# A change to a kernel

A Trainium2 kernel in raw Bass. Each change is traced through the code before it is run; then its result is given, and at the end why.

## The inputs

From the reference program:

~~~python
D_MODEL = 1024
BATCH = 1
SEQ = 512
DEPTH = 1
DEC_BATCH = 1
DEC_SEQ = 1024
PAST_LEN = 128
MIX_DIM = D_MODEL
POOL_WINDOWS = (2, 4, 8, 16)
N_POOL_GROUPS = len(POOL_WINDOWS)
POOL_DIM = MIX_DIM // 2
POOL_GROUP_DIM = POOL_DIM // N_POOL_GROUPS
N_HEADS = 8
QK_NOPE_DIM = 64
QK_ROPE_DIM = 32
V_HEAD_DIM = 64
ATTN_DIM = N_HEADS * V_HEAD_DIM
Q_LORA_RANK = 384
KV_LORA_RANK = 256
ROPE_THETA = 10000.0
Q_BLOCK = 128
IN_PROJ_DIM = POOL_DIM + Q_LORA_RANK + KV_LORA_RANK + QK_ROPE_DIM
N_EXPERTS = 16
CAPACITY_FACTOR = 2
FFN_HIDDEN = 512
LN_EPS = 1e-5
RMS_EPS = 1e-6
DEEPNORM_ALPHA = (2.0 * DEPTH) ** 0.25
DEEPNORM_BETA = (8.0 * DEPTH) ** -0.25
kernel_name = "hybrid_pool_mla_expert_choice_encoder"
_drawn_inputs = setup_inputs
def setup_inputs(seed: int = 0) -> dict:
    key = jax.random.key(seed)
    ks = jax.random.split(key, 24)
    f32 = jnp.float32
    L = DEPTH
    def nrm(k, shape, scale):
        return jax.random.normal(k, shape, f32) * scale
    return {
        "x_prompt": jax.random.normal(ks[0], (BATCH, SEQ, D_MODEL), f32),
        "x_sample": jax.random.normal(ks[1], (DEC_BATCH, DEC_SEQ, D_MODEL), f32),
        "ln_in_g": 1.0 + nrm(ks[2], (D_MODEL,), 0.02),
        "ln_in_b": nrm(ks[3], (D_MODEL,), 0.02),
        "w_in": nrm(ks[4], (L, D_MODEL, IN_PROJ_DIM), D_MODEL ** -0.5),
        "w_pool": nrm(ks[5], (L, N_POOL_GROUPS, POOL_GROUP_DIM, POOL_GROUP_DIM), POOL_GROUP_DIM ** -0.5),
        "pool_scale": 1.0 + nrm(ks[6], (L, POOL_DIM), 0.1),
        "q_norm_g": 1.0 + nrm(ks[7], (L, Q_LORA_RANK), 0.02),
        "w_uq": nrm(ks[8], (L, Q_LORA_RANK, N_HEADS * (QK_NOPE_DIM + QK_ROPE_DIM)), Q_LORA_RANK ** -0.5),
        "kv_norm_g": 1.0 + nrm(ks[9], (L, KV_LORA_RANK), 0.02),
        "w_ukv": nrm(ks[10], (L, KV_LORA_RANK, N_HEADS * (QK_NOPE_DIM + V_HEAD_DIM)), KV_LORA_RANK ** -0.5),
        "w_o": nrm(ks[11], (L, MIX_DIM, D_MODEL), MIX_DIM ** -0.5 * DEEPNORM_BETA),
        "ln1_g": 1.0 + nrm(ks[12], (L, D_MODEL), 0.02),
        "ln1_b": nrm(ks[13], (L, D_MODEL), 0.02),
        "w_router": nrm(ks[14], (L, D_MODEL, N_EXPERTS), D_MODEL ** -0.5),
        "w_gate": nrm(ks[15], (L, N_EXPERTS, D_MODEL, FFN_HIDDEN), D_MODEL ** -0.5),
        "w_up": nrm(ks[16], (L, N_EXPERTS, D_MODEL, FFN_HIDDEN), D_MODEL ** -0.5),
        "w_down": nrm(ks[17], (L, N_EXPERTS, FFN_HIDDEN, D_MODEL), FFN_HIDDEN ** -0.5 * DEEPNORM_BETA),
        "ln2_g": 1.0 + nrm(ks[18], (L, D_MODEL), 0.02),
        "ln2_b": nrm(ks[19], (L, D_MODEL), 0.02),
    }
def setup_inputs(seed=0):
    import zlib
    import numpy as np
    out = dict(_drawn_inputs(seed))
    spreads = {}
    factors = {'ln_in_b': 2.879,
     'q_norm_g': 8.0,
     'kv_norm_g': 8.0,
     'ln2_g': 24.351,
     'ln2_b': 23.88,
     'pool_scale': 4.472,
     'ln1_g': 2.677,
     'ln1_b': 3.73}
    for name, (base, spread) in spreads.items():
        noise = np.random.default_rng([zlib.crc32(name.encode()), seed]).standard_normal(out[name].shape)
        drawn = base * np.exp(spread * noise) if base else spread * noise
        out[name] = __import__('jax').numpy.asarray(drawn.astype(out[name].dtype))
    for name, factor in factors.items():
        out[name] = (out[name] * factor).astype(out[name].dtype)
    return out
~~~

## The kernel

This version passes the check below. Parts that the changes do not touch are left out, as marked.

~~~python
from contextlib import ExitStack
import concourse.bass as bass
from concourse import mybir
import numpy as np
F32, F32R, U32, I32 = mybir.dt.float32, mybir.dt.float32r, mybir.dt.uint32, mybir.dt.int32
ALU, ACT, AX = mybir.AluOpType, mybir.ActivationFunctionType, mybir.AxisListType
P = 128
D = 1024
S_SAMPLE, S_PROMPT = 1024, 512
T = S_SAMPLE + S_PROMPT
N_TILES = T // P
SAMPLE_TILES = S_SAMPLE // P
POOL_WINDOWS = (2, 4, 8, 16)
POOL_DIM, GROUP = 512, 128
N_HEADS, NOPE, ROPE, V_DIM = 8, 64, 32, 64
QK = NOPE + ROPE
Q_RANK, KV_RANK = 384, 256
IN_DIM = POOL_DIM + Q_RANK + KV_RANK + ROPE
N_EXPERTS, FFN = 16, 512
CAP_SAMPLE, CAP_PROMPT = 2 * S_SAMPLE // N_EXPERTS, 2 * S_PROMPT // N_EXPERTS
# ... lines 21 to 23 left out
KD = D // P
QT_, KVT_ = Q_RANK // P, KV_RANK // P
# ... lines 26 to 28 left out
    def sb(self, name, shape, dt=F32):
        return self.ctx.enter_context(self.nc.sbuf_tensor(name, shape, dt))
    def ps(self, name, shape=(P, 512)):
        return self.ctx.enter_context(self.nc.psum_tensor(name, list(shape), F32))
    def sem(self, name):
        self.sems.append(self.ctx.enter_context(self.nc.semaphore(name)))
        return self.sems[-1]
# ... lines 36 to 38 left out
    for n, after in zip(numbers, numbers[1:] + [None]):
# ... lines 40 to 42 left out
def three_passes(nc, out, a_hi, a_lo, b_hi, b_lo, first, last):
    nc.tensor.matmul(out, a_hi, b_hi, start=first, stop=False)
    nc.tensor.matmul(out, a_hi, b_lo, start=False, stop=False)
    return nc.tensor.matmul(out, a_lo, b_hi, start=False, stop=last)
def wait_carrier(nc, cell):
    nc.vector.memset(cell[:, :], 0.0)
def f32(ap):
    return ap.bitcast(F32)
def phase_project(nc, ident, dram, late, handed):
    with ExitStack() as ctx:
        m = Scope(nc, ctx)
        x_in = m.sb("x_in", [P, 2, D])
        x0 = m.sb("x0", [P, 2, D])
# ... lines 56 to 63 stand in the diff
        rstd = m.sb("ln_rstd", [P, 2])
        half_neg = m.sb("minus_half", [P, 2])
        eps = m.sb("eps_ln_rms_rms", [P, 3])
        carrier = m.sb("wait_carrier", [P, 1])
# ... lines 68 to 74 left out
        q_g, kv_g = m.sb("q_norm_gain", [P, QT_]), m.sb("kv_norm_gain", [P, KVT_])
        qT, kvT = m.sb("qT", [P, QT_, 2 * P]), m.sb("kvT", [P, KVT_, 2 * P])
        qT_hi, qT_lo = m.sb("qT_hi", [P, QT_, 2 * P], F32R), m.sb("qT_lo", [P, QT_, 2 * P], F32R)
        kvT_hi, kvT_lo = m.sb("kvT_hi", [P, KVT_, 2 * P], F32R), m.sb("kvT_lo", [P, KVT_, 2 * P], F32R)
        krT_hi, krT_lo = m.sb("krT_hi", [KR, 2 * P], F32R), m.sb("krT_lo", [KR, 2 * P], F32R)
        uT, u_stored = late.uT, late.u_stored
        v_out = m.sb("v_out", [P, 2, N_HEADS, 2, V_DIM], F32R)
        ps_tr = [m.ps(f"ps_transpose{b}") for b in range(2)]
        ps_lat = [m.ps(f"ps_lat{b}") for b in range(2)]
        ps_u = [m.ps(f"ps_u{b}") for b in range(2)]
# ... lines 85 to 91 stand in the diff
        x_centred, x_scaled, x0_done = m.sem("a_x_centred"), m.sem("a_x_scaled"), m.sem("a_x0_done")
        x0_stored = [m.sem(f"a_x0_stored{s}") for s in range(2)]
        tr_done, tr_hi_done, tr_lo_done = m.sem("a_tr_done"), m.sem("a_tr_hi_done"), m.sem("a_tr_lo_done")
        lat_done, sq_done, rms_eps, rms_done = m.sem("a_lat_done"), m.sem("a_sq_done"), m.sem("a_rms_eps"), m.sem("a_rms_done")
# ... lines 96 to 99 left out
        kr_hi_done, kr_lo_done, q_hi_done, q_lo_done = (m.sem("a_" + x) for x in ("kr_hi_done", "kr_lo_done", "q_hi_done", "q_lo_done"))
        v_done, v_hi_done, v_lo_done = m.sem("a_v_done"), m.sem("a_v_hi_done"), m.sem("a_v_lo_done")
        v_stored = [m.sem(f"a_v_stored{s}") for s in range(2)]
        q_stored, kv_stored, kr_stored = m.sem("a_q_stored"), m.sem("a_kv_stored"), m.sem("a_kr_stored")
# ... lines 104 to 110 stand in the diff
        block = ctx.enter_context(nc.Block())
        @block.sync
# ... lines 113 to 139 stand in the diff
                return dram[name][t * P:(t + 1) * P, :]
            def x_moves(j, s):
                if j + 1 < N_BLOCKS:
                    sp.wait_ge(x_centred, 2 * j + s + 1)
                    load_x(rows_of(2 * j + 2 + s), s)
                sp.wait_ge(x0_done, 2 * j + s + 1)
                sp.dma_start(dram["x0"][(2 * j + s) * P:(2 * j + s + 1) * P, :], x0[:, s, :]).then_inc(x0_stored[s], 16)
            def store_u(j):
                cols = slice(j * 2 * P, (j + 1) * 2 * P)
                sp.wait_ge(u_copied, 2 * j + 2)
                sp.dma_start(dram["uT"].rearrange("(g p) t -> p g t", p=P)[:, :, cols], uT[:, :, :]).then_inc(u_stored, 16)
            def store_latents(j):
                cols = slice(j * 2 * P, (j + 1) * 2 * P)
                sp.wait_ge(kv_lo_done, 2 * j + 2)
                sp.wait_ge(kr_lo_done, 2 * j + 2)
                for part, kv, kr in (("hi", kvT_hi, krT_hi), ("lo", kvT_lo, krT_lo)):
                    sp.dma_start(dram["kvT_" + part].rearrange("(g p) t -> p g t", p=P)[:, :, cols], f32(kv[:, :, :])).then_inc(kv_stored, 16)
                    sp.dma_start(dram["krT_" + part][:, cols], f32(kr[:, :])).then_inc(kr_stored, 16)
                sp.wait_ge(q_lo_done, 2 * j + 2)
                for part, q in (("hi", qT_hi), ("lo", qT_lo)):
                    sp.dma_start(dram["qT_" + part].rearrange("(g p) t -> p g t", p=P)[:, :, cols], f32(q[:, :, :])).then_inc(q_stored, 16)
# ... lines 161 to 184 left out
        def _(pool):
# ... lines 186 to 188 left out
            pool.memset(k_rope[:, :, :], 0.0).then_inc(filled, 1)
            def reciprocal_std(j, s):
                pool.wait_ge(stats_done, 2 * j + s + 1)
                pool.tensor_tensor(rstd[:, s:s + 1], moments[:, s, 1:2], eps[:, 0:1], ALU.add).then_inc(eps_added, 1)
# ... lines 193 to 199 stand in the diff
                pool.tensor_tensor(rms[:, s, :], mean_sq[:, s, :], eps[:, 1:3], ALU.add).then_inc(rms_eps, 1)
                pool.wait_ge(rms_eps, 2 * j + s + 1)
                pool.tensor_tensor(rms[:, s, :], rms[:, s, :], half_neg[:, :], ALU.pow).then_inc(rms_done, 1)
            pool.wait_ge(filled, 4)
# ... lines 204 to 211 stand in the diff
            def step(i, last=False):
                for b in range(2):
                    j = 2 * i + b
                    latent_rms(j, 0)
                    if not (last and b == 1):
                        add_bias(j + 1, 1)
                    latent_rms(j, 1)
                    if not last:
                        reciprocal_std(j + 2, 0)
                        reciprocal_std(j + 2, 1)
                        add_bias(j + 2, 0)
            with pool.Fori(0, PAIRS - 1) as i:
                step(i)
            step(PAIRS - 1, last=True)
        @block.scalar
        def _(act):
            def round_x0T(j, s, slot):
                for h in range(2):
# ... lines 230 to 241 stand in the diff
                act.wait_ge(lat_done, 2 * (2 * j + s) + 1)
                act.wait_ge(sq_done, 2 * (2 * j + s))
                act.activation(squares[:, :], ps_lat[0][:, 0:Q_RANK], ACT.Square, scale=Q_RANK ** -0.5,
                               accum_out=mean_sq[:, s, 0:1]).then_inc(sq_done, 1)
                act.wait_ge(lat_done, 2 * (2 * j + s) + 2)
                act.wait_ge(sq_done, 2 * (2 * j + s) + 1)
                act.activation(squares[:, 0:KV_RANK], ps_lat[1][:, 0:KV_RANK], ACT.Square, scale=KV_RANK ** -0.5,
                               accum_out=mean_sq[:, s, 1:2]).then_inc(sq_done, 1)
            def copy_u(j, h):
                act.wait_ge(u_done, 2 * j + h + 1)
                act.wait_ge(u_stored, 16 * j)
                act.activation(uT[:, 2 * h:2 * h + 2, :], ps_u[h][:, :].rearrange("p (g t) -> p g t", g=2),
                               ACT.Copy).then_inc(u_copied, 1)
            def copy_latT(j, s):
                act.wait_ge(latT_scaled, 2 * (2 * j + s) + 2)
                cols = slice(s * P, (s + 1) * P)
                act.wait_ge(kv_stored, 32 * j)
                act.activation(kvT_hi[:, :, cols], kvT[:, :, cols], ACT.Copy).then_inc(kv_hi_done, 1)
                act.wait_ge(kr_stored, 32 * j)
                act.activation(krT_hi[:, cols], ps_qr[0:KR, Q_RANK:Q_RANK + P], ACT.Copy).then_inc(kr_hi_done, 1)
                act.wait_ge(q_stored, 32 * j)
                act.activation(qT_hi[:, :, cols], qT[:, :, cols], ACT.Copy).then_inc(q_hi_done, 1)
            def copy_v(j, s, bank):
                act.wait_ge(v_done, 2 * j + s + 1)
                act.wait_ge(v_stored[s], 16 * j)
                act.activation(v_out[:, s, :, 0, :], bank[:, :].rearrange("p (h v) -> p h v", v=V_DIM), ACT.Copy).then_inc(v_hi_done, 1)
            def step(i, last=False):
                for b in range(2):
                    j = 2 * i + b
                    if last and b == 1:
                        continue
                    for s in range(2):
                        square(j, s)
                        copy_u(j, s)
                        copy_latT(j, s)
                        round_x0T(j + 1, s, 1 - b)
                    for s in range(2):
                        copy_v(j, s, ps_u[s])
# ... lines 280 to 291 left out
        def _(dve):
            def statistics(j, s):
                dve.wait_ge(x_loaded[s], 16 * (j + 1))
                if not (isinstance(j, int) and j == 0):
                    dve.wait_ge(eps_added, 2 * j + s - 1)
                    dve.wait_ge(x_centred, 2 * j + s - 1)
                for h in range(2):
                    nc.vector.bn_stats(stats[:, s, h, :], x_in[:, s, h * 512:(h + 1) * 512]).then_inc(stats_part, 1)
                dve.wait_ge(stats_part, 2 * (2 * j + s) + 2)
                wait_carrier(nc, carrier)
                nc.vector.bn_aggr(moments[:, s, :], stats[:, s, :, :].rearrange("p h c -> p (h c)")).then_inc(stats_done, 1)
            def normalise(j, s):
                dve.wait_ge(rstd_done, 2 * j + s + 1)
                if not (isinstance(j, int) and j == 0):
                    dve.wait_ge(tr_done, 2 * (2 * j + s - 1))
                    dve.wait_ge(x0_stored[s], 16 * j)
                nc.vector.tensor_scalar(x0[:, s, :], x_in[:, s, :], moments[:, s, 0:1], rstd[:, s:s + 1],
                                        ALU.subtract, ALU.mult).then_inc(x_centred, 1)
                dve.wait_ge(x_centred, 2 * j + s + 1)
                nc.vector.tensor_tensor(x0[:, s, :], x0[:, s, :], ln_g[:, :], ALU.mult).then_inc(x_scaled, 1)
            def rest_x0T(j, s, slot):
                for h in range(2):
                    dve.wait_ge(tr_hi_done, 2 * (2 * j + s) + h + 1)
                    hi = x0T_hi[slot][:, 4 * h:4 * h + 4, s * P:(s + 1) * P]
                    nc.vector.tensor_tensor(x0T_lo[slot][:, 4 * h:4 * h + 4, s * P:(s + 1) * P],
                                            ps_tr[h][:, :].rearrange("p (k t) -> p k t", t=P), f32(hi),
                                            ALU.subtract).then_inc(tr_lo_done, 1)
            def scale_latents(j, s, position):
                dve.wait_ge(rms_done, 2 * j + s + 1)
                t = 2 * j + s
                nc.vector.tensor_scalar(lat[:, s, 0:Q_RANK], ps_lat[0][:, 0:Q_RANK], rms[:, s, 0:1], None,
                                        ALU.mult).then_inc(lat_scaled, 1)
                nc.vector.tensor_scalar(lat[:, s, Q_RANK:], ps_lat[1][:, 0:KV_RANK], rms[:, s, 1:2], None,
                                        ALU.mult).then_inc(lat_scaled, 1)
                raw = ps_lat[1][:, KV_RANK:KV_RANK + ROPE]
                cos = rope_cos[:, bass.ds(position, 1), :].rearrange("p a c -> p (a c)")
                sin = rope_sin[:, bass.ds(position, 1), :].rearrange("p a c -> p (a c)")
                nc.vector.tensor_tensor(kr_cos[:, s, :], raw, cos, ALU.mult).then_inc(kr_products, 1)
                nc.vector.tensor_tensor(kr_sin[:, s, :], raw, sin, ALU.mult).then_inc(kr_products, 1)
# ... lines 331 to 333 left out
                for h in range(2):
                    a = kr_cos[:, s:s + 1, h * half:(h + 1) * half].to_broadcast([P, 2, half])
                    b = kr_sin[:, s:s + 1, (1 - h) * half:(2 - h) * half].to_broadcast([P, 2, half])
                    nc.vector.tensor_tensor(both[:, :, h * half:(h + 1) * half], a, b, ALU.add).then_inc(lat_scaled, 1)
            def scale_latT(j, s):
# ... lines 339 to 341 left out
                nc.vector.tensor_tensor(qT[:, :, s * P:(s + 1) * P], ps_qr[:, 0:Q_RANK].rearrange("p (k t) -> p k t", t=P),
                                        q_g[:, :].unsqueeze(2).to_broadcast([P, QT_, P]), ALU.mult).then_inc(latT_scaled, 1)
                nc.vector.tensor_tensor(kvT[:, :, s * P:(s + 1) * P], ps_kv[:, 0:KV_RANK].rearrange("p (k t) -> p k t", t=P),
                                        kv_g[:, :].unsqueeze(2).to_broadcast([P, KVT_, P]), ALU.mult).then_inc(latT_scaled, 1)
                dve.wait_ge(kv_hi_done, t + 1)
                cols = slice(s * P, (s + 1) * P)
                nc.vector.tensor_tensor(kvT_lo[:, :, cols], kvT[:, :, cols], f32(kvT_hi[:, :, cols]), ALU.subtract).then_inc(kv_lo_done, 1)
                dve.wait_ge(kr_hi_done, t + 1)
                nc.vector.tensor_tensor(krT_lo[:, cols], ps_qr[0:KR, Q_RANK:Q_RANK + P], f32(krT_hi[:, cols]), ALU.subtract).then_inc(kr_lo_done, 1)
            def rest_qT(j, s):
                cols = slice(s * P, (s + 1) * P)
                dve.wait_ge(q_hi_done, 2 * j + s + 1)
                nc.vector.tensor_tensor(qT_lo[:, :, cols], qT[:, :, cols], f32(qT_hi[:, :, cols]), ALU.subtract).then_inc(q_lo_done, 1)
            def rest_v(j, s, bank):
# ... lines 356 to 377 stand in the diff
            normalise(1, 0)
            def step(i, positions, last=False):
                for b in range(2):
                    j = 2 * i + b
                    final = last and b == 1
                    scale_latents(j, 0, positions + 2 * b)
                    if not final:
                        normalise(j + 1, 1)
# ... lines 386 to 388 left out
                    if not final:
                        rest_x0T(j + 1, 0, 1 - b)
# ... lines 391 to 394 left out
                    if not final:
                        rest_x0T(j + 1, 1, 1 - b)
                    rest_qT(j, 1)
                    if not last:
                        statistics(j + 2, 0)
                        statistics(j + 2, 1)
                    for s in range(2):
                        rest_v(j, s, (ps_lat if final else ps_u)[s])
                    if not last:
                        normalise(j + 2, 0)
            with dve.Fori(0, PAIRS - 1) as i:
                step(i, 4 * i)
            step(PAIRS - 1, 0, last=True)
        @block.tensor
        def _(pe):
            def transpose_x0(j, s):
                pe.wait_ge(x0_done, 2 * j + s + 1)
                for h in range(2):
                    t = 2 * j + s
                    if not (isinstance(t, int) and t == 0):
                        pe.wait_ge(tr_lo_done, 2 * t + h - 1)
                    for k in range(4):
                        last = nc.tensor.transpose(ps_tr[h][:, k * P:(k + 1) * P],
                                                   x0[:, s, (4 * h + k) * P:(4 * h + k + 1) * P], ident[:, :])
                    last.then_inc(tr_done, 1)
            def latents(j, s, slot):
                t = 2 * j + s
# ... lines 422 to 442 stand in the diff
                if 1 in groups:
                    last.then_inc(u_done, 1)
            def transpose_latents(j, s):
                t = 2 * j + s
                pe.wait_ge(lat_scaled, 4 * t + 4)
                if not (isinstance(t, int) and t == 0):
# ... lines 449 to 452 left out
                nc.tensor.transpose(ps_qr[:, Q_RANK:Q_RANK + P], k_rope[:, s, :], ident[:, :])
                for k in range(KVT_):
                    last = nc.tensor.transpose(ps_kv[:, k * P:(k + 1) * P],
                                               lat[:, s, Q_RANK + k * P:Q_RANK + (k + 1) * P], ident[:, :])
# ... lines 457 to 463 stand in the diff
                for k in range(KVT_):
                    last = three_passes(nc, bank[:, :], kvT_hi[:, k, s * P:(s + 1) * P], kvT_lo[:, k, s * P:(s + 1) * P],
                                        wv_hi[:, k, :], wv_lo[:, k, :], k == 0, k == KVT_ - 1)
                last.then_inc(v_done, 1)
# ... lines 468 to 480 stand in the diff
                    pool_inputs(j, 1, b)
                    transpose_latents(j, 1)
                    transpose_x0(j + 1, 1)
                    for s in range(2):
# ... lines 485 to 491 stand in the diff
            latents(LAST, 1, 1)
            transpose_latents(LAST, 0)
            pool_inputs(LAST, 0, 1)
            transpose_latents(LAST, 1)
            values(LAST, 0, ps_lat[0])
            pool_inputs(LAST, 1, 1, range(1))
            values(LAST, 1, ps_lat[1])
            pool_inputs(LAST, 1, 1, range(1, 2))
def phase_attention(nc, ident, dram, late, handed):
    with ExitStack() as ctx:
        m = Scope(nc, ctx)
        BLK = 512
        PAIRS, BLOCKS, UNITS = N_HEADS // 2, 6, 12
# ... lines 505 to 507 left out
        first_step = [[b for b, _ in steps].index(b) for b in range(BLOCKS)]
# ... lines 509 to 512 left out
        SPLIT = (0, 1, 2, 6, 7, 8)
        def output_parts(n):
            return [(u, part) for u in range(UNITS) for part in range(2 if u in SPLIT else 1) if last_step[u] + 2 + part == n]
        def o_cols(unit):
            return slice(unit % 2 * 2 * P, (unit % 2 + 1) * 2 * P)
        def finished_at(n):
            return [u for u in range(UNITS) if last_step[u] + (4 if u in SPLIT else 3) == n]
# ... lines 520 to 556 left out
        wq_widened, w_hi_done, w_lo_done = m.sem("b_wq_widened"), m.sem("b_w_hi_done"), m.sem("b_w_lo_done")
# ... lines 558 to 573 left out
        def _(sp):
            v_rows = dram["v"].rearrange("(t p) c -> p t c", p=P)
            def load_v(column, head):
                sp.dma_start(f32(v_parts[:, :, head, :, :].rearrange("p t a v -> p t (a v)")),
                             v_rows[:, :, bass.ds(column, 2 * V_DIM)]).then_inc(v_loaded[head], 16)
            def load_latents(name, hi, lo, blk, loaded):
                cols = slice(blk * BLK, (blk + 1) * BLK)
                for part, to in (("hi", hi), ("lo", lo)):
                    sp.dma_start(f32(to[:, :, cols]), dram[name + part].rearrange("(k p) t -> p k t", p=P)[:, :, cols]).then_inc(loaded[blk], 16)
            def load_rotary(head, cols, loaded):
                for part, to in (("hi", k_hi), ("lo", k_lo)):
                    sp.dma_start(f32(to[0:2 * ROPE, head, cols]), dram["krT_" + part][:, cols]).then_inc(loaded, 16)
# ... lines 586 to 597 left out
            def step(i, last=False):
                if not last:
                    at = [sp.snap((i + 1) * 2 * size) for size in (QK, 1)]
                    sp.wait_ge(w_lo_done, 2 * i + 2)
                    handed.load_weights(nc, sp, dram, *at)
                for b in range(BLOCKS):
                    head, blk = b // 3, b % 3
                    first = POOL_DIM + (2 * i + head) * V_DIM
                    rows = bass.ds(first if last else sp.snap(first), V_DIM)
                    if blk == 2 and not last:
                        sp.wait_ge(o_done, UNITS * i + 2 * b + 2)
                        load_v(sp.snap((2 * i + 2 + head) * 2 * V_DIM), head)
                    sp.wait_ge(o_added, UNITS * i + 2 * b + 2)
                    sp.dma_start(dram["mixT"][rows, blk * BLK:(blk + 1) * BLK], o_out[:, b % 2, :]).then_inc(
                        o_late_stored[b - 4] if b >= 4 else o_stored[b % 2], 16)
                    sp.wait_ge(inv_done, STEPS * i + last_step[2 * b + 1] + 1)
                    of_head = dram["inv"][bass.ds(2 * i + head if last else sp.snap(2 * i + head), 1), :]
                    tiles = slice(4 * blk, 4 * blk + 4)
                    with nc.allow_non_contiguous_dma("a float per row, once a block"):
                        sp.dma_start(of_head.rearrange("h (t p) -> p (h t)", p=P)[:, tiles], inv_sum[:, head, tiles]).then_inc(inv_stored[head][blk], 16)
# ... lines 618 to 620 left out
            for s in range(2):
                sp.wait_ge(o_stored[s], 32 * PAIRS)
                sp.wait_ge(inv_stored[s][0], 16 * PAIRS)
        @block.gpsimd
        def _(pool):
# ... lines 626 to 629 left out
            for start, n in ((0, S_SAMPLE), (S_SAMPLE, S_PROMPT)):
# ... lines 631 to 635 left out
                for g, window in enumerate(POOL_WINDOWS):
# ... lines 637 to 644 left out
                    src, dst, other = u_in, sum_a, sum_b
                    pool.tensor_tensor(dst[:, 1:width], u_in[:, 0:width - 1], u_in[:, 1:width], ALU.add).then_inc(window_step, 1)
                    steps += 1
                    reach, size = 1, 2
                    while size < window:
                        src, dst, other = dst, other, dst
                        half = size // 2
                        lo, hi = reach + half, width - (reach - 1) - half
                        pool.wait_ge(window_step, steps)
                        pool.tensor_tensor(dst[:, lo:hi], src[:, lo - half:hi - half], src[:, lo + half:hi + half], ALU.add).then_inc(window_step, 1)
                        steps += 1
                        reach, size = lo, 2 * size
                    body = slice(PAD, PAD + n)
                    pool.wait_ge(window_step, steps)
                    pool.tensor_tensor(dst[:, body], dst[:, body], inv_count[:, 0:n], ALU.mult).then_inc(window_step, 1)
                    pool.wait_ge(window_step, steps + 1)
                    pool.tensor_tensor(dst[:, body], dst[:, body], u_in[:, body], ALU.subtract).then_inc(window_step, 1)
                    steps += 2
                    pool.wait_ge(window_step, steps)
                    pool.dma_start(dram["dT"][g * GROUP:(g + 1) * GROUP, start:start + n], dst[:, body]).then_inc(d_stored, 16)
            pool.wait_ge(d_stored, 16 * loads)
        @block.scalar
        def _(act):
            def round_weights(i):
                act.wait_ge(wk_loaded, 32 * (i + 1))
                act.wait_ge(k_done, 3 * i)
                act.activation(wk_hi[:, :, :], wk_raw[:, :, :, :].rearrange("p t h c -> p t (h c)"), ACT.Copy).then_inc(w_hi_done, 1)
                act.wait_ge(wq_widened, 4 * (i + 1))
                act.wait_ge(q_done, BLOCKS * i)
                act.activation(wq_hi[:, :, :, :], wq_wide[:, :, :, :], ACT.Copy).then_inc(w_hi_done, 1)
# ... lines 675 to 706 left out
            def step(i, last=False):
                for n in range(STEPS):
                    for unit in finished_at(n):
                        copy_low(i, unit)
                    if n:
                        round_probsT(i, n - 1)
                    ahead = next_block(i, n, last)
                    in_block = n - first_step[steps[n][0]]
                    if ahead and in_block == 1 and is_prompt(n):
                        round_q(*ahead)
                    exponent(i, n)
                    if ahead and in_block == 1 and not is_prompt(n):
                        round_q(*ahead)
                    if n == first_step[4] + 1 and not last:
                        round_weights(i + 1)
                copy_low(i, UNITS - 3)
                round_probsT(i, STEPS - 1)
                if not last:
                    round_keys(i + 1, (0, 1))
                copy_low(i, UNITS - 2)
                if not last:
                    round_keys(i + 1, (2,))
                copy_low(i, UNITS - 1)
# ... lines 730 to 736 left out
        def _(dve):
# ... lines 738 to 768 left out
            def rest_probsT(i, n):
# ... lines 770 to 775 left out
                for h in range(2):
                    dve.wait_ge(t_hi_done, HALVES * i + 2 * n + h + 1)
                    at = half_place(n, h)
# ... lines 779 to 830 left out
        def _(pe):
# ... lines 832 to 896 left out
            def step(i, last=False):
                for n in range(STEPS):
                    ahead = next_block(i, n, last)
                    scores(i, n)
                    if n:
                        transpose_probs(i, n - 1)
                    if ahead and n == first_step[steps[n][0]]:
                        query_block(*ahead)
                    for unit, part in output_parts(n):
                        outputs(i, unit, part)
                transpose_probs(i, STEPS - 1)
                if not last:
                    key_block(i + 1, 0)
                    key_block(i + 1, 1)
                outputs(i, UNITS - 2)
                if not last:
                    key_block(i + 1, 2)
                outputs(i, UNITS - 1)
# ... lines 915 to 936 left out
class ExpertWeights:
    CHUNK, HALF, N_CHUNKS = 2048, FFN // 2, 6
    EARLY = 4
    GATE, UP, DOWN = (0, 2), (1, 3), (4, 5)
    def __init__(self, m, dram):
        self.dram = dram
        self.raw = m.sb("w_raw", [P, self.N_CHUNKS, self.CHUNK])
        self.hi = [m.sb(f"w_hi{c}", [P, self.CHUNK], F32R) for c in range(self.EARLY)]
        self.lo = [m.sb(f"w_lo{c}", [P, self.CHUNK], F32R) for c in range(self.EARLY)]
        self.loaded = [m.sem(f"expert_loaded{c}") for c in range(self.N_CHUNKS)]
        self.hi_done, self.lo_done = m.sem("expert_hi_done"), m.sem("expert_lo_done")
    def load(self, sp, e, c):
        if c in self.DOWN:
            rows = slice((c - 4) * 2 * P, (c - 3) * 2 * P)
            src = self.dram["w_down"][bass.ds(e, 1), rows, :].rearrange("e (k p) d -> p (e k) d", p=P)
            dst = self.raw[:, c, :].rearrange("p (k d) -> p k d", d=D)
        else:
# ... lines 954 to 956 left out
            dst = self.raw[:, c, :].rearrange("p (k f) -> p k f", f=self.HALF)
        sp.dma_start(dst, src).then_inc(self.loaded[c], 16)
def phase_mix(nc, ident, dram, route, experts, late, first_rows):
    with ExitStack() as ctx:
        m = Scope(nc, ctx)
        w_raw = experts.raw[:, :, :].rearrange("p c (h d) -> p (c h) d", d=D)
        w_hi = [experts.hi[k // 2][:, k % 2 * D:(k % 2 + 1) * D] for k in range(KD)]
        w_lo = [experts.lo[k // 2][:, k % 2 * D:(k % 2 + 1) * D] for k in range(KD)]
# ... lines 965 to 968 left out
        x0, x1, acc = m.sb("x0_again", [P, 2, D]), m.sb("x1", [P, 2, D]), m.sb("acc_out", [P, 2, D])
        ln_g, ln_b = m.sb("ln1_g_all", [P, D]), m.sb("ln1_b_all", [P, D])
        stats, moments, rstd = m.sb("ln1_stats", [P, 2, 2, 6]), m.sb("ln1_moments", [P, 2, 2]), m.sb("ln1_rstd", [P, 2])
# ... lines 972 to 978 left out
        HALF_SAMPLE, HALF_PROMPT = S_SAMPLE // 2, S_PROMPT // 2
# ... lines 980 to 982 left out
        value, index = m.sb("topk_value", [P, CAP_SAMPLE + CAP_PROMPT]), m.sb("topk_index", [P, CAP_SAMPLE + CAP_PROMPT], U32)
# ... lines 984 to 993 left out
        w_loaded = [m.sem(f"c_w_loaded{k}") for k in range(KD)]
        w_hi_done, w_lo_done = m.sem("c_w_hi_done"), m.sem("c_w_lo_done")
# ... lines 996 to 1000 left out
        wo_done, summed, stats_part, stats_done = m.sem("c_wo_done"), m.sem("c_summed"), m.sem("c_stats_part"), m.sem("c_stats_done")
        eps_added, rstd_done, centred, scaled, x1_done = (m.sem("c_" + x) for x in ("eps_added", "rstd_done", "centred", "scaled", "x1_done"))
# ... lines 1003 to 1012 left out
        JOIN = sum(a + b for a, b in EARLY_TOPK.values())
# ... lines 1014 to 1031 left out
        def _(sp):
# ... lines 1033 to 1092 left out
        def _(pool):
# ... lines 1094 to 1103 left out
            def step(s, slot=None):
                slot = s % 2 if slot is None else slot
                if not has(s, 0):
                    return
                pool.wait_ge(stats_done, s + 1)
                pool.tensor_tensor(rstd[:, slot:slot + 1], moments[:, slot, 1:2], eps[:, :], ALU.add).then_inc(eps_added, 1)
                pool.wait_ge(eps_added, s + 1)
                pool.tensor_tensor(rstd[:, slot:slot + 1], rstd[:, slot:slot + 1], half_neg[:, :], ALU.pow).then_inc(rstd_done, 1)
                if isinstance(s, int) and s == N_TILES - 1:
                    return
                pool.wait_ge(scaled, s + 1)
                pool.tensor_tensor(x1[:, slot, :], x1[:, slot, :], ln_b[:, :], ALU.add).then_inc(x1_done, 1)
# ... lines 1116 to 1126 left out
        def _(act):
# ... lines 1128 to 1141 left out
            def step(s, slot=None):
                slot = s % 2 if slot is None else slot
                if has(s, 2):
                    act.wait_ge(logits_done, s - 1)
                    act.activation(logitsT[:, :], ps_r[0:N_EXPERTS, 0:P], ACT.Copy).then_inc(logits_copied, 1)
                if has(s, -1) and not (isinstance(s, int) and s + 1 >= N_TILES):
                    round_attention(s + 1, 1 - slot)
                    round_pool(s + 1, 1 - slot)
                if has(s, 1):
                    if not isinstance(s, int) or s >= 3:
                        act.wait_ge(acc_stored[1 - slot], 16 * ((s - 1) // 2) if isinstance(s, int) else 8 * (s - 1 - (1 - slot)))
                    act.wait_ge(x1_done, s)
                    act.activation(acc[:, 1 - slot, :], x1[:, 1 - slot, :], ACT.Copy, scale=ALPHA).then_inc(acc_done, 1)
                if has(s, 2):
                    act.wait_ge(r_max_done, s - 1)
                    act.activation(e_logits[:, :], ps_a[:, 0:N_EXPERTS], ACT.Exp, bias=neg_max[:, :],
                                   accum_out=e_sum[:, :]).then_inc(r_exp_done, 1)
                if has(s, 1):
                    for h in range(2):
                        if has(s, 2):
                            act.wait_ge(logits_done, s - 1)
                        act.wait_ge(t_done, 2 * (s - 1) + h + 1)
                        act.activation(x1T[:, 4 * h:4 * h + 4, :], ps_t[h][:, :].rearrange("p (k t) -> p k t", t=P),
                                       ACT.Copy).then_inc(t_copied, 1)
# ... lines 1166 to 1171 left out
        def _(dve):
# ... lines 1173 to 1222 left out
            def step(s, slot=None):
# ... lines 1224 to 1265 left out
                if has(s, 2):
                    dve.wait_ge(aff_turned, s - 1)
                    rows = rows_of(s - 2)
                    if rows == quarter(0):
                        to = affT[rows, bass.ds((s - 2) * P, P)]
                    elif rows == quarter(1):
                        at = (s - 2) * P - HALF_SAMPLE
                        to = affT[rows, at:at + P]
                    else:
                        at = (s - 2 - SAMPLE_TILES) % 2 * P
                        to = left[(JOIN - 1) % 2][rows, at:at + P]
# ... lines 1277 to 1292 left out
            for x, source in enumerate((index, value)):
                for part in range(4):
# ... lines 1295 to 1298 left out
                    to = lists[rows, x, :]
                    if part >= 2:
                        got = got.unsqueeze(1).to_broadcast([N_EXPERTS, 2, CAP_PROMPT])
                        to = to.rearrange("p (a c) -> p a c", a=2)
# ... lines 1303 to 1310 left out
            first, second = (lambda x: by_list(x)[:, :, 0:N_EXPERTS]), (lambda x: by_list(x)[:, :, 32:32 + N_EXPERTS])
# ... lines 1312 to 1323 left out
        def _(pe):
# ... lines 1325 to 1397 left out
class OutputNorm:
# ... lines 1399 to 1402 left out
        self.nc, self.dram = nc, dram
        rows = experts.raw[:, :, :].rearrange("p c (h d) -> p (c h) d", d=D)
        self.a, self.y = [rows[:, b, :] for b in range(self.SLOTS)], [rows[:, self.SLOTS + b, :] for b in range(self.SLOTS)]
        self.ln_g, self.ln_b = m.sb("ln2_g_all", [P, D]), m.sb("ln2_b_all", [P, D])
        self.g_wide, self.b_wide, self.unused = g_wide, b_wide, unused
        self.stats, self.moments = m.sb("ln2_stats", [P, 2, 2, 6]), m.sb("ln2_moments", [P, N_TILES, 2])
        self.rstd, self.minus_mean = m.sb("ln2_rstd", [P, N_TILES]), m.sb("ln2_minus_mean", [P, N_TILES])
# ... lines 1410 to 1434 left out
    def store(self, sp, t):
        self.wait_y(sp, t)
        name, first = ("y_sample", 0) if t < SAMPLE_TILES else ("y_prompt", SAMPLE_TILES)
# ... lines 1438 to 1441 left out
    def deviations_and_sum(self, pool):
        def reciprocal_std(pair):
            at = slice(2 * pair, 2 * pair + 2)
# ... lines 1445 to 1449 left out
        def add_bias(t):
            if t in self.ENDS_ON_VECTOR:
                return
            pool.wait_ge(self.scaled, len([x for x in range(t + 1) if x not in self.ENDS_ON_VECTOR]))
            y = self.y[t % self.SLOTS]
            pool.tensor_tensor(y, y, self.ln_b[:, :], ALU.add).then_inc(self.y_by_pool, 1)
# ... lines 1456 to 1489 left out
    def statistics_and_product(self, dve):
        nc = self.nc
        on_vector = [t for t in range(N_TILES) if t not in self.SUMS_ON_SCALAR]
        def statistics(t):
            if t not in on_vector:
                return
            n = on_vector.index(t)
            self.wait_loaded(dve, t)
            if n > 1:
                dve.wait_ge(self.stats_by_vector, n - 1)
            for h in range(2):
                nc.vector.bn_stats(self.stats[:, n % 2, h, :], self.a[t % self.SLOTS][:, h * 512:(h + 1) * 512]).then_inc(self.stats_part, 1)
            dve.wait_ge(self.stats_part, 2 * n + 2)
            wait_carrier(nc, self.carrier)
            nc.vector.bn_aggr(self.moments[:, t, :], self.stats[:, n % 2, :, :].rearrange("p h c -> p (h c)")).then_inc(self.stats_by_vector, 1)
# ... lines 1505 to 1529 left out
def phase_experts(nc, ident, dram, route, experts, first_rows):
    with ExitStack() as ctx:
        m = Scope(nc, ctx)
        CS, CP = CAP_SAMPLE, CAP_PROMPT
        N = CS + CP
        FT = FFN // P
        CHUNK, HALF, N_CHUNKS = experts.CHUNK, experts.HALF, experts.N_CHUNKS
        GATE, UP, DOWN = experts.GATE, experts.UP, experts.DOWN
        raw, loaded = experts.raw, experts.loaded
        w_hi = experts.hi + [m.sb(f"w_hi{c}", [P, CHUNK], F32R) for c in range(experts.EARLY, N_CHUNKS)]
        w_lo = experts.lo + [m.sb(f"w_lo{c}", [P, CHUNK], F32R) for c in range(experts.EARLY, N_CHUNKS)]
# ... lines 1541 to 1569 left out
        def _(sp):
# ... lines 1571 to 1591 left out
        def _(pool):
# ... lines 1593 to 1641 left out
            def step(e):
                copy_lists(e, 5 * e + 2)
                gather_rows(e + 2, 5 * e + 3)
                scatter_rows(e, 5 * e + 5)
# ... lines 1646 to 1654 left out
        def _(act):
# ... lines 1656 to 1715 left out
        def _(dve):
# ... lines 1717 to 1719 left out
            def rest_x(e, pair):
                dve.wait_ge(x_hi_done, 4 * e + pair + 1)
                hi = f32(xT[:, 2 * pair:2 * pair + 2, 0:N])
# ... lines 1723 to 1768 left out
        def _(pe):
# ... lines 1770 to 1782 left out
            def gate_or_up(ps, chunk, f, done):
                for k in range(KD):
                    at = slice(k * HALF + f % 2 * P, k * HALF + (f % 2 + 1) * P)
# ... lines 1786 to 1801 left out
            def down(e, last_expert=False):
                pe.wait_ge(ys_scaled, e)
                hi = slice(0, CS)
# ... lines 1805 to 1867 left out
def build(nc, phases="ABCD"):
    dram = {}
    for name, shape in INPUTS.items():
        dram[name] = nc.dram_tensor("in_" + name, shape, F32, kind="ExternalInput").ap()
    for name, a in constants().items():
        dram[name] = nc.dram_tensor("in_" + name, a.shape, F32, kind="ExternalInput").ap()
    for name, shape in SCRATCH.items():
        dram[name] = nc.dram_tensor("scratch_" + name, shape, F32).ap()
    dram["y_prompt"] = nc.dram_tensor("y_prompt", (S_PROMPT, D), F32, kind="ExternalOutput").ap()
    dram["y_sample"] = nc.dram_tensor("y_sample", (S_SAMPLE, D), F32, kind="ExternalOutput").ap()
    with ExitStack() as ctx:
# ... lines 1879 to 1881 left out
        with nc.Block() as block:
            @block.gpsimd
            def _(pool):
# ... lines 1885 to 1913 left out
~~~

## The check

Each version is built for the chip and then run in the instruction-level simulator with its race detector on. The run must end, and the outputs must be finite and agree with the reference within bounds. A version can fail by a data race, a semaphore race, a deadlock, NaN or inf, wrong values, a read of memory that it has not written, or a refusal by the build. The simulator fills memory that was never written with NaN and refuses most reads of bytes that still belong to an earlier tile.

## Change 1, to the kernel above

~~~diff
--- before.py
+++ after.py
@@ -56,8 +56,8 @@
         ln_g, ln_b = m.sb("ln_in_g_all", [P, D]), m.sb("ln_in_b_all", [P, D])
         x0T_hi = [m.sb(f"x0T_hi{s}", [P, KD, 2 * P], F32R) for s in range(2)]
         x0T_lo = [m.sb(f"x0T_lo{s}", [P, KD, 2 * P], F32R) for s in range(2)]
-        RING = 5
-        w_raw = m.sb("w_in_raw", [P, RING, IN_DIM])
+        LAT, SPLITS = IN_DIM - POOL_DIM, 2 * KD + KVT_
+        w_raw = m.sb("w_in_raw", [P, KD * LAT])
         w_hi, w_lo = m.sb("w_in_hi", [P, KD, IN_DIM], F32R), m.sb("w_in_lo", [P, KD, IN_DIM], F32R)
         wv_hi, wv_lo = m.sb("w_v_hi", [P, KVT_, 512], F32R), m.sb("w_v_lo", [P, KVT_, 512], F32R)
         stats, moments = m.sb("ln_stats", [P, 2, 2, 6]), m.sb("ln_moments", [P, 2, 2])
@@ -85,7 +85,7 @@
         ps_qr, ps_kv = m.ps("ps_latT_q_rope"), m.ps("ps_latT_kv")
         x_loaded = [m.sem(f"a_x_loaded{s}") for s in range(2)]
         consts_loaded, ln_loaded = m.sem("a_consts_loaded"), m.sem("a_ln_loaded")
-        w_loaded = [m.sem(f"a_w_loaded{s}") for s in range(RING)]
+        w_loaded = [m.sem(f"a_w_loaded{s}") for s in range(KD)]
         w_hi_done, w_lo_done = m.sem("a_w_hi_done"), m.sem("a_w_lo_done")
         stats_part, stats_done = m.sem("a_stats_part"), m.sem("a_stats_done")
         eps_added, rstd_done = m.sem("a_eps_added"), m.sem("a_rstd_done")
@@ -104,7 +104,17 @@
         filled = m.sem("a_filled")
         N_BLOCKS = N_TILES // 2
         PAIRS = N_BLOCKS // 2
-        X0T_AFTER = (3, 6)
+        X0T_AFTER = (1, 5)
+        def part(c):
+            if c < KD:
+                at, cols, k = c * LAT, slice(POOL_DIM, IN_DIM), c
+            elif c < 2 * KD:
+                at, cols, k = (c - KD) * POOL_DIM, slice(0, POOL_DIM), c - KD
+            else:
+                at, cols, k = KD * POOL_DIM + (c - 2 * KD) * 512, slice(0, 512), c - 2 * KD
+            hi, lo = (w_hi, w_lo) if c < 2 * KD else (wv_hi, wv_lo)
+            size = cols.stop - cols.start
+            return w_raw[:, at:at + size], hi[:, k, cols], lo[:, k, cols]
         SPLIT = Q_RANK
         LAST = N_BLOCKS - 1
         late.done_with = [x.num for x in m.sems]
@@ -113,27 +123,30 @@
         def _(sp):
             def load_x(rows, s):
                 sp.dma_start(x_in[:, s, :], rows).then_inc(x_loaded[s], 16)
-            for s in range(2):
-                load_x(dram["x_sample"][s * P:(s + 1) * P, :], s)
             w_ukv_v = dram["w_ukv"].rearrange("(t p) (h c) -> t p h c", p=P, c=NOPE + V_DIM)
             def load_w(c):
-                if c >= RING:
-                    sp.wait_ge(w_lo_done, c - RING + 1)
-                if c < KD:
-                    sp.dma_start(w_raw[:, c % RING, :], dram["w_in"][c * P:(c + 1) * P, :]).then_inc(w_loaded[c % RING], 16)
+                to = part(c)[0]
+                if c >= KD:
+                    sp.wait_ge(w_lo_done, c - KD + 1)
+                if c < 2 * KD:
+                    k, cols = c % KD, slice(POOL_DIM, IN_DIM) if c < KD else slice(0, POOL_DIM)
+                    sp.dma_start(to, dram["w_in"][k * P:(k + 1) * P, cols]).then_inc(w_loaded[c % KD], 16)
                 else:
-                    dst = w_raw[:, c % RING, 0:512].rearrange("p (h v) -> p h v", v=V_DIM)
-                    sp.dma_start(dst, w_ukv_v[c - KD][:, :, NOPE:]).then_inc(w_loaded[c % RING], 16)
+                    sp.dma_start(to.rearrange("p (h v) -> p h v", v=V_DIM), w_ukv_v[c - 2 * KD][:, :, NOPE:]).then_inc(w_loaded[c % KD], 16)
+            load_x(dram["x_sample"][0:P, :], 0)
             for dst, name in ((ln_g, "ln_in_g"), (ln_b, "ln_in_b")):
                 sp.dma_start(dst[:, :], dram[name].partition_broadcast(P)).then_inc(ln_loaded, 16)
-            for c in range(RING):
+            load_x(dram["x_sample"][P:2 * P, :], 1)
+            for c in range(KD):
                 load_w(c)
             sp.dma_start(rope_cos[:, :, :], dram["rope_cos"]).then_inc(consts_loaded, 16)
             sp.dma_start(rope_sin[:, :, :], dram["rope_sin"]).then_inc(consts_loaded, 16)
+            for c in range(KD, 2 * KD):
+                load_w(c)
             with nc.allow_non_contiguous_dma("a gain per partition, once"):
                 sp.dma_start(q_g[:, :], dram["q_norm_g"].rearrange("(t p) -> p t", p=P)).then_inc(consts_loaded, 16)
                 sp.dma_start(kv_g[:, :], dram["kv_norm_g"].rearrange("(t p) -> p t", p=P)).then_inc(consts_loaded, 16)
-            for c in range(RING, KD + KVT_):
+            for c in range(2 * KD, SPLITS):
                 load_w(c)
             def rows_of(t):
                 name, t = ("x_sample", t) if t < SAMPLE_TILES else ("x_prompt", t - SAMPLE_TILES)
@@ -193,7 +206,7 @@
                 pool.wait_ge(eps_added, 2 * j + s + 1)
                 pool.tensor_tensor(rstd[:, s:s + 1], rstd[:, s:s + 1], half_neg[:, 0:1], ALU.pow).then_inc(rstd_done, 1)
             def add_bias(j, s):
-                pool.wait_ge(x_scaled, 2 * j + s + 1)
+                pool.wait_ge(x_scaled, 2 * j + s - 1)
                 pool.tensor_tensor(x0[:, s, :], x0[:, s, :], ln_b[:, :], ALU.add).then_inc(x0_done, 1)
             def latent_rms(j, s):
                 pool.wait_ge(sq_done, 2 * (2 * j + s + 1))
@@ -204,8 +217,6 @@
             for s in range(2):
                 reciprocal_std(0, s)
             pool.wait_ge(ln_loaded, 32)
-            for s in range(2):
-                add_bias(0, s)
             for s in range(2):
                 reciprocal_std(1, s)
             add_bias(1, 0)
@@ -230,12 +241,10 @@
                     act.wait_ge(tr_done, 2 * (2 * j + s) + h + 1)
                     act.activation(x0T_hi[slot][:, 4 * h:4 * h + 4, s * P:(s + 1) * P],
                                    ps_tr[h][:, :].rearrange("p (k t) -> p k t", t=P), ACT.Copy).then_inc(tr_hi_done, 1)
-            for c in range(KD + KVT_):
-                act.wait_ge(w_loaded[c % RING], 16 * (c // RING + 1))
-                if c < KD:
-                    act.activation(w_hi[:, c, :], w_raw[:, c % RING, :], ACT.Copy).then_inc(w_hi_done, 1)
-                else:
-                    act.activation(wv_hi[:, c - KD, :], w_raw[:, c % RING, 0:512], ACT.Copy).then_inc(w_hi_done, 1)
+            for c in range(SPLITS):
+                raw, hi, _ = part(c)
+                act.wait_ge(w_loaded[c % KD], 16 * (c // KD + 1))
+                act.activation(hi, raw, ACT.Copy).then_inc(w_hi_done, 1)
                 if c in X0T_AFTER:
                     round_x0T(0, X0T_AFTER.index(c), 0)
             def square(j, s):
@@ -356,22 +365,30 @@
                 dve.wait_ge(v_hi_done, 2 * j + s + 1)
                 nc.vector.tensor_tensor(v_out[:, s, :, 1, :], bank[:, :].rearrange("p (h v) -> p h v", v=V_DIM),
                                         f32(v_out[:, s, :, 0, :]), ALU.subtract).then_inc(v_lo_done, 1)
-            for s in range(2):
-                statistics(0, s)
+            def normalise_first(s):
+                dve.wait_ge(stats_done, s + 1)
+                nc.vector.scalar_tensor_tensor(out=x0[:, s, :], in0=x_in[:, s, :], scalar=moments[:, s, 0:1], in1=ln_g[:, :],
+                                               op0=ALU.subtract, op1=ALU.mult).then_inc(x_centred, 1)
+                dve.wait_ge(rstd_done, s + 1)
+                dve.wait_ge(x_centred, s + 1)
+                nc.vector.scalar_tensor_tensor(out=x0[:, s, :], in0=x0[:, s, :], scalar=rstd[:, s:s + 1], in1=ln_b[:, :],
+                                               op0=ALU.mult, op1=ALU.add).then_inc(x0_done, 1)
+            def rest_w(c):
+                raw, hi, lo = part(c)
+                dve.wait_ge(w_hi_done, c + 1)
+                nc.vector.tensor_tensor(lo, raw, f32(hi), ALU.subtract).then_inc(w_lo_done, 1)
+            statistics(0, 0)
             dve.wait_ge(filled, 4)
             dve.wait_ge(ln_loaded, 32)
-            for s in range(2):
-                normalise(0, s)
-            for c in range(KD + KVT_):
-                dve.wait_ge(w_hi_done, c + 1)
-                if c < KD:
-                    nc.vector.tensor_tensor(w_lo[:, c, :], w_raw[:, c % RING, :], f32(w_hi[:, c, :]),
-                                            ALU.subtract).then_inc(w_lo_done, 1)
-                else:
-                    nc.vector.tensor_tensor(wv_lo[:, c - KD, :], w_raw[:, c % RING, 0:512], f32(wv_hi[:, c - KD, :]),
-                                            ALU.subtract).then_inc(w_lo_done, 1)
-                if c in X0T_AFTER:
-                    rest_x0T(0, X0T_AFTER.index(c), 0)
+            normalise_first(0)
+            statistics(0, 1)
+            rest_w(0)
+            rest_x0T(0, 0, 0)
+            normalise_first(1)
+            for c in range(1, SPLITS):
+                rest_w(c)
+                if c == X0T_AFTER[1]:
+                    rest_x0T(0, 1, 0)
             dve.wait_ge(consts_loaded, 64)
             for s in range(2):
                 statistics(1, s)
@@ -422,21 +439,31 @@
                 pe.wait_ge(tr_lo_done, 4 * j + 2 * s + 2)
                 pe.wait_ge(lat_scaled, 4 * t)
                 pe.wait_ge(kr_products, 2 * t)
-                for h, (c0, c1) in enumerate(((POOL_DIM, POOL_DIM + SPLIT), (POOL_DIM + SPLIT, IN_DIM))):
+                halves = ((POOL_DIM, POOL_DIM + SPLIT), (POOL_DIM + SPLIT, IN_DIM))
+                if isinstance(t, int) and t == 0:
                     for k in range(KD):
-                        if isinstance(t, int) and t == 0 and h == 0:
-                            pe.wait_ge(w_lo_done, k + 1)
+                        pe.wait_ge(w_lo_done, k + 1)
+                        for h, (c0, c1) in enumerate(halves):
+                            last = three_passes(nc, ps_lat[h][:, 0:c1 - c0], x0T_hi[slot][:, k, 0:P], x0T_lo[slot][:, k, 0:P],
+                                                w_hi[:, k, c0:c1], w_lo[:, k, c0:c1], k == 0, k == KD - 1)
+                            if k == KD - 1:
+                                last.then_inc(lat_done, 1)
+                    return
+                for h, (c0, c1) in enumerate(halves):
+                    for k in range(KD):
                         a_hi, a_lo = (x[slot][:, k, s * P:(s + 1) * P] for x in (x0T_hi, x0T_lo))
                         last = three_passes(nc, ps_lat[h][:, 0:c1 - c0], a_hi, a_lo,
                                             w_hi[:, k, c0:c1], w_lo[:, k, c0:c1], k == 0, k == KD - 1)
                     last.then_inc(lat_done, 1)
-            def pool_inputs(j, h, slot, groups=range(2)):
+            def pool_inputs(j, h, slot, groups=range(2), first=False):
                 pe.wait_ge(u_copied, 2 * j)
                 if h:
                     pe.wait_ge(v_lo_done, 2 * j)
                 for g in groups:
                     c0 = (2 * h + g) * P
                     for k in range(KD):
+                        if first and h == 0 and g == 0:
+                            pe.wait_ge(w_lo_done, KD + k + 1)
                         last = three_passes(nc, ps_u[h][:, g * 2 * P:(g + 1) * 2 * P],
                                             w_hi[:, k, c0:c0 + P], w_lo[:, k, c0:c0 + P],
                                             x0T_hi[slot][:, k, :], x0T_lo[slot][:, k, :], k == 0, k == KD - 1)
@@ -457,7 +484,7 @@
                 last.then_inc(latT_done, 1)
             def values(j, s, bank):
                 if isinstance(j, int) or s == 0:
-                    pe.wait_ge(w_lo_done, KD + KVT_)
+                    pe.wait_ge(w_lo_done, SPLITS)
                 pe.wait_ge(kv_lo_done, 2 * j + s + 1)
                 if not (isinstance(j, int) and j == LAST):
                     pe.wait_ge(u_copied, 2 * j + s + 1)
@@ -468,13 +495,13 @@
             for s in range(2):
                 transpose_x0(0, s)
             latents(0, 0, 0)
-            def step(i, last=False):
+            def step(i, last=False, first=False):
                 for b in range(2):
                     j = 2 * i + b
                     if last and b == 1:
                         continue
                     pe.wait_ge(tr_lo_done, 4 * j + 4)
-                    pool_inputs(j, 0, b)
+                    pool_inputs(j, 0, b, first=first and b == 0)
                     transpose_latents(j, 0)
                     transpose_x0(j + 1, 0)
                     latents(j, 1, b)
@@ -485,7 +512,8 @@
                         values(j, s, ps_u[s])
                     latents(j + 1, 0, 1 - b)
                     pe.wait_ge(v_lo_done, 2 * j + 1)
-            with pe.Fori(0, PAIRS - 1) as i:
+            step(0, first=True)
+            for i in range(1, PAIRS - 1):
                 step(i)
             step(PAIRS - 1, last=True)
             pe.wait_ge(tr_lo_done, 4 * LAST + 4)
~~~

### Trace

1. The diff, in order.
   - `w_raw` goes from `[P, 5, 1184]` to `[P, 5376]`. `LAT` is 672 and `SPLITS` is 18.
   - `w_loaded` grows from 5 to 8 semaphores.
   - `X0T_AFTER` becomes (1, 5), and `part(c)` maps a piece to its raw, hi and lo slices.
   - SP reorders the x, ln, weight and constant loads.
   - `add_bias` waits `x_scaled` at two less, and Pool drops `add_bias(0, s)`.
   - ScalarE splits 18 pieces.
   - VectorE gains `normalise_first` and `rest_w`, and the prologue is reordered.
   - PE: `latents` for tile 0 goes k-outer over both banks. `pool_inputs` gets `first`. `values` waits `SPLITS`. The Fori over i becomes Python steps 0 and 1.

2. Slices of `part`. Pieces 0..7 sit at 672c, the last ending at 5376, which is the width. Pieces 8..15 sit at 512(c-8) and end at 4096. Pieces 16 and 17 are 4096..4608 and 4608..5120. The destinations are columns 512..1184 of row k, then 0..512 of row k, then `wv_hi[:, 0..1, 0:512]`. Together they cover every byte of `w_hi`, `w_lo`, `wv_hi` and `wv_lo`, and the tensor itself is 544 floats smaller than before.

3. Can a reload overwrite a raw piece still being read? `load_w(c)` waits `w_lo_done >= c - KD + 1`.
   - c=8 writes 0..512, inside piece 0, and waits 1.
   - c=9 writes 512..1024, touching pieces 0 and 1, and waits 2.
   - c=12 writes 2048..2560, in piece 3 (2016..2688), and waits 5.
   - c=15 writes 3584..4096, in pieces 5 and 6, and waits 8.
   - c=16 writes 4096..4608, in piece 6, and waits 9.
   - c=17 writes 4608..5120, in pieces 6 and 7, and waits 10.

   Pieces 8..15 end at 4096, so pieces 16 and 17 do not touch them. The ScalarE read is covered too, since `rest_w` waits `w_hi_done >= c + 1` before it increments `w_lo_done`.

4. Can completions on `w_loaded[c % 8]` mix? Semaphore 0 carries c=0, 8 and 16. Load 8 is issued after `w_lo_done >= 1`, so after ScalarE passed 16. Load 16 follows `w_lo_done >= 9`, so after it passed 32. ScalarE waits 16, 32, 48. The Trainium skill's DMA page warns about two DMAs in flight sharing one semaphore, and here no two are in flight on one.

5. `normalise_first(s)`. The first op gives (x - mean) * g and the second gives that * rstd + b, equal to the old product and bias. Inputs are float32 in SBUF starting at partition 0, with `[P, 1]` scalars, so the quadrant hang of the Vector page does not arise. `stats_done >= s+1` guards the mean, `rstd_done >= s+1` the reciprocal, `x_centred >= s+1` the in-place read, and `ln_loaded >= 32` precedes both gains and biases. `x_centred` rises after x_in is read, which is what SP's `load_x` relies on.

6. Counts of `x_scaled`. `normalise_first` adds none, so `normalise(1, 0)` makes it 1 and `normalise(1, 1)` makes it 2. `add_bias(1, 0)` waits 2+0-1 = 1 and `add_bias(1, 1)` waits 2. `add_bias(5, 1)` waits 10, and ten normalises exist for j=1..5. The counts agree.

7. `x0_done` now comes from two engines: VectorE makes 1 and 2, Pool 3 onward. Could Pool's increment satisfy a wait meant for tile 1? Pool needs `x_scaled >= 1` from `normalise(1, 0)`. VectorE issues that after `rest_x0T(0, 1, 0)`, which needs `tr_hi_done` 3 and 4, hence `tr_done` 3 and 4, hence PE past `x0_done >= 2`. That chain puts both VectorE increments before Pool's first.

8. Reuse of rstd. Pool's `reciprocal_std(1, 0)` overwrites `rstd[:, 0]` after `stats_done >= 3`. The second op of `normalise_first` reads it and VectorE never waits that op directly. The same chain through PE and ScalarE back to `rest_x0T` shows both reads complete before `statistics(1, 0)` is issued. The moments are guarded by `x_centred >= 1` and `eps_added >= 1` in `statistics(1, 0)`.

9. x0 reuse. `normalise(1, 0)` waits `tr_done >= 2` and `x0_stored[0] >= 16`. SP's store of tile 0 waits `x0_done >= 1`. `normalise(1, 1)` waits 4 and `x0_stored[1] >= 16`. Both readers are covered.

10. Does the prologue deadlock?
    - SP issues x tile 0, ln, x tile 1 and eight weight loads with no wait.
    - VectorE does statistics and `normalise_first(0)`, giving `x0_done` 1.
    - PE transposes tile 0.
    - ScalarE does pieces 0 and 1, then `round_x0T(0, 0)`.
    - VectorE does `rest_w(0)`, then `rest_x0T(0, 0)`, giving `tr_lo_done` 2. Piece 1 on ScalarE needs only its load.
    - `normalise_first(1)` gives `x0_done` 2. PE transposes tile 1 after `tr_lo_done` 1 and 2.
    - ScalarE reaches piece 5 and rounds it; VectorE's piece 5 follows.

    PE has both transposes ahead of `latents(0, 0, 0)`. SP's wait for `w_lo_done` up to 10 needs nothing behind it in its own queue: the gain loads are awaited only after all 18 pieces, and x for block 1 after that.

11. Tile 0 latents. For k, `w_lo_done >= k+1` covers columns 512..1184 of row k, hi and lo. The two groups go to `ps_lat[0]` (384 columns) and `ps_lat[1]` (288), separate banks, each starting at k=0. By the PSUM page a first matmul clears bits only in its own bank, so interleaving loses nothing. `lat_done` rises for h=0, then h=1, and ScalarE then reads bank 0 while PE may write bank 1, with no collision. Tile 1 runs after all eight waits.

12. Pool columns. `pool_inputs(0, 0, 0, first=True)` waits 9..16 in g=0, so g=1 and h=1 follow on the same queue. `values` waits 18. ScalarE writes columns 0..512 while PE reads 512 and up, disjoint bytes.

13. PE unrolled. `PAIRS` is 3, so the steps are 0, 1 and last, as before. With j an integer, `values(0, s)` still waits `u_copied`, since only j == LAST skips it. `transpose_latents(0, 0)` now skips the waits on lines 449 to 452. Those lines are only partly printed, and with t=0 no earlier tile exists to wait for. `latents(1, 0, 1)` has t=2 and takes the ordinary branch.

14. Names. `part` is shadowed only inside `store_latents` in the printed lines, a function of its own. `hi`, `raw` and `_` are local to the engine functions. Three more semaphores are a small growth.

15. Forecast: no fault is found. The riskiest new access is the reload of `w_raw` at a 512 pitch over pieces of pitch 672, closed by `sp.wait_ge(w_lo_done, c - KD + 1)`. Next is the shared `x0_done`, closed by the `tr_hi_done` wait in `rest_x0T(0, 1, 0)`. The remaining doubt lies in unprinted lines and in how the detector treats a semaphore fed by two engines.

Verdict before the run: it passes the check (chance of passing: 87 in 100).

### Result

The version passed the check.

## Why change 1 passed

A near version failed with a semaphore race:

~~~text
SemaphoreRace: SP (I-95) increments semaphore 120:a_w_loaded4 from 16 to 32 and is not ordered after Activation (I-402)'s wait for it >= 16, which can be met by SP (I-80) (incremented it to 16) and also by this update: on hardware the wait may pass after either.
~~~

From that version to this one:

~~~diff
--- before.py
+++ after.py
@@ -115,8 +115,5 @@
             hi, lo = (w_hi, w_lo) if c < 2 * KD else (wv_hi, wv_lo)
             size = cols.stop - cols.start
-            return w_raw[:, at:at + size], hi[:, k, cols], lo[:, k, cols], at, size
-        def freed_by(c):
-            _, _, _, at, size = part(c)
-            return (at + size - 1) // LAT + 1
+            return w_raw[:, at:at + size], hi[:, k, cols], lo[:, k, cols]
         SPLIT = Q_RANK
         LAST = N_BLOCKS - 1
@@ -131,5 +128,5 @@
                 to = part(c)[0]
                 if c >= KD:
-                    sp.wait_ge(w_lo_done, freed_by(c))
+                    sp.wait_ge(w_lo_done, c - KD + 1)
                 if c < 2 * KD:
                     k, cols = c % KD, slice(POOL_DIM, IN_DIM) if c < KD else slice(0, POOL_DIM)
@@ -246,5 +243,5 @@
                                    ps_tr[h][:, :].rearrange("p (k t) -> p k t", t=P), ACT.Copy).then_inc(tr_hi_done, 1)
             for c in range(SPLITS):
-                raw, hi, _, _, _ = part(c)
+                raw, hi, _ = part(c)
                 act.wait_ge(w_loaded[c % KD], 16 * (c // KD + 1))
                 act.activation(hi, raw, ACT.Copy).then_inc(w_hi_done, 1)
@@ -378,5 +375,5 @@
                                                op0=ALU.mult, op1=ALU.add).then_inc(x0_done, 1)
             def rest_w(c):
-                raw, hi, lo, _, _ = part(c)
+                raw, hi, lo = part(c)
                 dve.wait_ge(w_hi_done, c + 1)
                 nc.vector.tensor_tensor(lo, raw, f32(hi), ALU.subtract).then_inc(w_lo_done, 1)
~~~

The place most easily broken is the reuse of eight `w_loaded` semaphores by 18 loads, closed by `sp.wait_ge(w_lo_done, c - KD + 1)`. Load c reuses the semaphore of load c - 8. `w_lo_done` reaches c - 7 only after `rest_w(c - 8)`, which waits `w_hi_done`, so ScalarE has already passed its wait on the earlier value.

The near version used `freed_by(c)`, which counts only pieces whose bytes the load overwrites. For c=12 the load ends at float 2559; 2559 // 672 + 1 = 4. Pieces 0 to 3 free those bytes, but `w_loaded[4]` belongs to piece 4. SP could therefore raise it from 16 to 32 while ScalarE's wait for piece 4 at 16 was still open. The message names exactly `a_w_loaded4`, 16 to 32. The passing line waits 5. For c=8 to 11 both formulas give 1 to 4; they first differ at c=12.

The deciding rule, that an increment must be ordered after a wait it could also meet or after the increments that the wait counted, fits the message. The Trainium skill's DMA page supports it: two DMAs in flight on one semaphore can mix their per-engine increments, so 16 need not mean that load 4 landed. A chip run of either version: not run.

The trace in hindsight. The forecast was right. Step 4 decided it: load 8 is issued after `w_lo_done` 1 and load 16 after 9, so ScalarE has passed 16 and 32; the same count holds for c=12 at 5. Step 15 ranks the byte overlap as the riskiest access; the near version kept those bytes safe with smaller counts and failed on the semaphore, though the same line closes both. Step 13 rests partly on left-out lines of `transpose_latents`. The pass settles, for the simulator, the doubt about `x0_done` being fed by two engines.

To carry over. When a ring of DMA buffers is re-cut so that buffers and semaphores no longer pair up, check two conditions for each reload: the overwritten bytes are free, and the earlier wait on the reused semaphore has already been passed, or the increments that it counted have already been made.
